# A change to a kernel

A Trainium2 kernel in raw Bass. Each change is traced through the code before it is run; then its result is given, and at the end why.

## The inputs

From the reference program:

~~~python
D_MODEL = 1024
BATCH = 1
SEQ = 256
DEPTH = 1
FOURIER_GROUPS = 4
FOURIER_GROUP_DIM = 128
D_FOURIER = FOURIER_GROUPS * FOURIER_GROUP_DIM
D_CONV = D_MODEL
CONV_WIDTH = 3
N_BRANCHES = 2
D_IN_PROJ = D_FOURIER + 3 * D_CONV + N_BRANCHES * D_MODEL
N_EXPERTS = 16
EC_CAPACITY = 2
D_EXPERT = 2048
N_MOD = 6
RMS_EPS = 1e-6
HEAD_DIM = 64
NSA_HEADS = 8
NSA_KV_GROUPS = 2
NSA_HPG = NSA_HEADS // NSA_KV_GROUPS
NSA_WIDTH = NSA_HEADS * HEAD_DIM
NSA_KV_WIDTH = NSA_KV_GROUPS * HEAD_DIM
CMP_LEN = 32
CMP_STRIDE = 16
CMP_HIDDEN = 2 * HEAD_DIM
SLC_BLOCK = 64
SLC_TOPN = 16
WINDOW = 512
MOBA_HEADS = 8
MOBA_WIDTH = MOBA_HEADS * HEAD_DIM
MOBA_BLOCK = 256
MOBA_TOPK = 3
TOTAL_HEADS = NSA_HEADS + MOBA_HEADS
Q_CHUNK = 32
COL_WIDTHS = (NSA_WIDTH, 6 * NSA_KV_WIDTH, 3 * NSA_HEADS, NSA_WIDTH, 3 * MOBA_WIDTH, MOBA_WIDTH, 2 * D_MODEL)
IN_COLS = NSA_WIDTH + 6 * NSA_KV_WIDTH + 3 * NSA_HEADS + NSA_WIDTH + 3 * MOBA_WIDTH + MOBA_WIDTH + 2 * D_MODEL
DEPTH_3 = 2
def setup_inputs(seed=0):
    out = dict(first_inputs(seed))
    for name, value in second_inputs(seed + 1).items():
        if name != "x":
            out[name + "_2"] = value
    for name, value in third_inputs(seed + 2).items():
        if name != "x":
            out[name + "_3"] = value
    return out
def setup_inputs(seed=0):
    import zlib
    import numpy as np
    out = dict(_drawn_inputs(seed))
    spreads = {}
    factors = {'g_norm_mix': 3.807,
     'b_gate': 8.0,
     'g_norm_moe': 5.534,
     'b_router': 8.0,
     'cmp_pe_k_2': 8.0,
     'na_rpb_3': 6.211,
     'diff_lambda_3': 6.296,
     'diff_subln_3': 2.78,
     'mla_q_norm_3': 8.0,
     'mla_kv_norm_3': 8.0}
    for name, (base, spread) in spreads.items():
        noise = np.random.default_rng([zlib.crc32(name.encode()), seed]).standard_normal(out[name].shape)
        drawn = base * np.exp(spread * noise) if base else spread * noise
        out[name] = __import__('jax').numpy.asarray(drawn.astype(out[name].dtype))
    for name, factor in factors.items():
        out[name] = (out[name] * factor).astype(out[name].dtype)
    return out
~~~

## The kernel

This version passes the check below. Parts that the changes do not touch are left out, as marked.

~~~python
import math
from contextlib import ExitStack
import numpy as np
import concourse.bass as bass
from concourse import mybir
ALU = mybir.AluOpType
ACT = mybir.ActivationFunctionType
AX_X = mybir.AxisListType.X
F32 = mybir.dt.float32
F32R = mybir.dt.float32r
P = 128
T = 256
TT = T // P
D = 1024
KT = D // P
EPS = 1e-6
NE = 16
CAP = 2 * T // NE
# ... lines 19 to 25 left out
HD = 64
# ... lines 27 to 45 left out
def build_constants():
# ... lines 47 to 66 left out
    c["slots"] = np.tile(np.arange(CAP) - 999.0, (P, 4))
# ... lines 68 to 72 left out
    mult = sum(((np.abs(rel) <= w // 2) & (rel % d == 0)).astype(np.int64) for w, d in NDIL)
    add = np.zeros((P, REL))
# ... lines 75 to 77 left out
    at, pos = {}, 0
    for n in names:
        at[n] = (pos, c[n].shape[1])
# ... lines 81 to 86 left out
    return kept, at, dft, np.concatenate([hot, add], axis=1).astype(np.float32)
def slope(i):
    return float(np.float32(2.0 ** (-8.0 * (i + 1) / NHEAD)))
def names(prefix, n):
    return [f"{prefix}{i}" for i in range(n)]
# ... lines 92 to 95 left out
def with_ada(pieces):
    out = []
    for n in pieces:
        out.append(n)
        if n in ADA_AFTER:
            out.append(f"ada{ADA_AFTER[n]}")
# ... lines 102 to 108 stand in the diff
          + names("mA", 4) + names("mB", 4) + names("yt", 4)
          + ["wa0", "wa1", "wb0", "wb1", "wa2", "wa3", "wb2", "wb3"] + names("wo2_", 4))
AT = {n: i for i, n in enumerate(PIECES)}
LP = (names("n4_", 4) + ["cq", "ckv", "qa0", "cqT", "ckvT", "ka0"] + names("uq", 2) + names("ukv", 2) + ["va0"]
      + names("qm", 2) + names("km", 2) + ["qb0", "kb0", "vb0", "qc0", "kc0", "vc0"] + names("mix", 4) + names("wo3_", 4)
      + names("n5_", 4) + names("gu", 22) + names("down", 4))
assert len(AT) == len(PIECES)
# ... lines 116 to 124 left out
UNITS += names("wf", 2) + names("wc", 2) + names("wo", 2)
# ... lines 126 to 130 left out
L3 = names("win", 6) + names("wo", 2) + names("gu", 11) + names("dn", 6)
L3AT = {n: i for i, n in enumerate(L3)}
assert len(L3) % RING == 0
# ... lines 134 to 230 left out
def program(nc, a, cst_at, out):
    with ExitStack() as ctx:
        def sb(name, cols, parts=P):
            return ctx.enter_context(nc.sbuf_tensor(name, [parts, cols], F32))[:, :]
        def sem(name):
            return ctx.enter_context(nc.semaphore(name))
# ... lines 237 to 252 left out
        psum = ctx.enter_context(nc.psum_tensor("psum", [P, 8, 512], F32))[:, :, :]
        def K(name):
            o, n = cst_at[name]
            return cst[:, o:o + n]
        def R(at, kt, c=2):
            return arena_r[:, at:at + c * kt * T].rearrange("p (c k t) -> p c k t", c=c, k=kt)
        ident, ones = K("ident"), K("ones")
# ... lines 260 to 276 left out
        ga_at = pl.at
        gaT = pl(KT * T).rearrange("p (k t) -> p k t", k=KT)
# ... lines 279 to 292 left out
        wr = top(KT * 32).rearrange("p (k e) -> p k e", k=KT)
        brow = top(NE)
        assert pl.at <= ARENA - KT * 32 - NE
        early = Place(ga_at)
# ... lines 297 to 299 left out
        assert early.at <= ga_at + KT * T
        xn1 = vT.rearrange("p k t -> p (k t)").rearrange("p (t d) -> p t d", t=TT)
        mtmp = uf.rearrange("p t n -> p (t n)")
        pm = Place(base1)
        xn2 = pm(TT * D).rearrange("p (t d) -> p t d", t=TT)
        xTm = pm(KT * T).rearrange("p (k t) -> p k t", k=KT)
        gate_y = pm(T)
        sel = pm(TT * CAP).rearrange("p (t c) -> p t c", t=TT)
        rep = pm(TT * P).rearrange("p (t n) -> p t n", t=TT)
        selT = pm(T)
        xg = pm(T)
        xs_e = pm(KT * CAP).rearrange("p (j c n) -> p j c n", j=4, c=2)
        xeT = pm(KT * CAP).rearrange("p (k c) -> p k c", k=KT)
        routing = Place(pm.at)
        hT = pm(4 * P).rearrange("p (s n) -> p s n", s=4)
        sil = pm(512)
        gu = pm(512)
        lgp = routing(T)
        work = routing(T)
        mk = routing(T)
        cnt = routing(T)
        lg = routing(TT * NE).rearrange("p (t e) -> p t e", t=TT)
        ex = routing(TT * NE).rearrange("p (t e) -> p t e", t=TT)
        top8 = routing(8)
# ... lines 324 to 333 stand in the diff
        p2.at = 3 * D
        qaT = p2(4 * T).rearrange("p (k t) -> p k t", k=4)
        yR = R(3 * D, KT)
# ... lines 337 to 341 left out
        assert wide.at <= p2.at
# ... lines 343 to 369 left out
        p3.at = 3 * D
# ... lines 371 to 392 left out
        p3.at = act_end
        t5b = p3(8 * TT * T).rearrange("p (h t n) -> p h t n", h=8, t=TT)
        pj.at = p3.at
# ... lines 396 to 403 left out
        neghalf = small(2)
        mod = small(48)
        Am, Bm, Af = small(8), small(8), small(8)
        ssq, rstd = small(2), small(2)
        ssq4 = small(8)
# ... lines 409 to 421 left out
        spare = small(NJ3)
        lamcur, jratio = small(1), small(1)
        wmin, wrec = (small(TT * 8).rearrange("p (t h) -> p t h", t=TT) for _ in range(2))
# ... lines 425 to 436 left out
        g_ready = sem("g_ready")
        g_free = [sem(f"g_free{i}") for i in range(4)]
        in_x, in_cst, in_vec, in_b1 = sem("in_x"), sem("in_cst"), sem("in_vec"), sem("in_b1")
        in_moe = sem("in_moe")
        consts_set = sem("consts_set")
        n_sq, n_ms, n_rstd, n_xn = sem("n_sq"), sem("n_ms"), sem("n_rstd"), sem("n_xn")
# ... lines 443 to 447 left out
        conv_done = sem("conv_done")
        z_done = sem("z_done")
        x1_done = sem("x1_done")
# ... lines 451 to 457 stand in the diff
        e_y, e_sc, e_acc = (sem(n) for n in ("e_y", "e_sc", "e_acc"))
        x3_done = sem("x3_done")
        g3_ready = sem("g3_ready")
# ... lines 461 to 463 left out
        p_step, x3_both = sem("p_step"), sem("x3_both")
# ... lines 465 to 486 left out
        def chunk(blk, c):
            _, n, kt, width, c0, cols, at, _ = (CH1, CH2, CH3)[blk][c]
# ... lines 489 to 504 left out
        def piece(eng, i, l=None):
            if l is None:
                eng.wait_ge(g_ready, i + 1)
            else:
                eng.wait_ge(g3_ready, l * LPN + (i + 1))
        def bank_free(eng, i, l=None):
            if i >= 4:
                if l is None:
                    eng.wait_ge(g_free[i % 4], i // 4)
                else:
                    eng.wait_ge(g3_free[i % 4], l * BANK3[i % 4] + i // 4)
        def taken(eng, *idx, l=None):
            for i in sorted({i % 4: i for i in sorted(idx)}.values()):
                if l is None:
                    eng.wait_ge(g_free[i % 4], i // 4 + 1)
                else:
                    eng.wait_ge(g3_free[i % 4], l * BANK3[i % 4] + (i // 4 + 1))
        def G(i):
            return psum[:, i % 4, :]
# ... lines 524 to 545 left out
        class High(Splitter):
            def split(self, c, i):
# ... lines 548 to 558 left out
                w, high, _ = chunk(blk, c)
                k = halves(blk, c)[i]
                nc.scalar.copy(high[:, k, :], w[:, k, :]).then_inc(c_high[blk], 1)
# ... lines 562 to 570 left out
        def job3(j, l):
# ... lines 572 to 579 left out
            bias = nab[:, h, t, :] if kind == "na" else t5b[:, h + 4 * (kind == "dil"), t, :]
            return dict(q=q3[:, 2 * (kind == "diff") + h // 2, qs], k=kp, widths=[P] * TT,
                        bias=bias, v=[v3[:, b, i, h * HD:h * HD + HD] for i in range(TT)],
# ... lines 583 to 601 left out
        def _(sp):
            sp.dma_start(cst, a["c_kept"]).then_inc(in_cst, 16)
            def unit(n, *moves):
                if n >= RING:
                    sp.wait_ge(g_ready, LAST[n - RING] + 1)
# ... lines 607 to 622 left out
            for i in range(11):
                win(i)
                if i == 0:
# ... lines 626 to 630 left out
                    for c in range(2):
                        sp.dma_start(wr.rearrange("p (j c) e -> p j c e", c=2)[:, :, c, 0:NE],
                                     a["w_router"].rearrange("l (j p c) e -> p (l j) c e", p=P, c=2)[:, :, c, :]).then_inc(in_moe, 16)
                    sp.dma_start(brow, a["b_router"].partition_broadcast(P).squeeze(1)).then_inc(in_moe, 16)
                    sp.dma_start(gbc, a["g_final"].unsqueeze(0).partition_broadcast(P).squeeze(1)).then_inc(in_moe, 16)
# ... lines 636 to 657 left out
            for i in free + [RING]:
# ... lines 659 to 665 left out
                sp.wait_ge(g_ready, LAST[prev] + 1)
# ... lines 667 to 681 left out
            def unit2(name, *moves):
                n = U2AT[name]
                if n < RING:
                    last = max(i for i in range(UPE) if moe_slot(1, i) == n)
                    sp.wait_ge(e_unit, (NE - 1) * UPE + last + 1)
                else:
                    sp.wait_ge(g_ready, LAST2[n - RING] + 1)
# ... lines 689 to 712 left out
            for l in range(LAYERS):
                def unit3(name, *moves):
                    n = L3AT[name]
                    if n < RING and l == 0:
                        prev = max(m for m in LAST2 if m % RING == n)
                        sp.wait_ge(g_ready, LAST2[prev] + 1)
# ... lines 719 to 762 left out
        def _(pool):
            nc.gpsimd.memset(neghalf, -0.5).then_inc(consts_set, 1)
# ... lines 765 to 768 left out
            nc.gpsimd.memset(wr.rearrange("p k e -> p (k e)"), 0.0).then_inc(consts_set, 1)
# ... lines 770 to 778 left out
            def root_of_quarters():
                quarters = ssq4.rearrange("p (t h) -> p t h", t=TT)
                step(nc.gpsimd.tensor_tensor(pair4, quarters[:, :, 0:2], quarters[:, :, 2:4], ALU.add))
                for t in range(TT):
                    o = sum_and_eps(rstd[:, t:t + 1], pair4[:, t, 0:1], pair4[:, t, 1:2])
                step(o)
                return root(rstd)
            def entry_roots(n):
                for t in range(TT):
                    pool.wait_ge(x4_sq, n * 4 + 2 * (t + 1))
                    step(sum_and_eps(rstd[:, t:t + 1], ssq4[:, 2 * t:2 * t + 1], ssq4[:, 2 * t + 1:2 * t + 2]))
                    root(rstd[:, t:t + 1]).then_inc(n3_rstd, 1)
            pool.wait_ge(n_sq, TT)
            step(nc.gpsimd.tensor_scalar(rstd, ssq, EPS, None, ALU.add))
            pool.wait_ge(consts_set, 1)
            root(rstd).then_inc(n_rstd, 1)
# ... lines 795 to 804 left out
            pool.dma_start(na_rep.rearrange("r (q n) -> r q n", q=GRID_W),
                           na_row.unsqueeze(1).broadcast_to([56, GRID_W, NAREL])).then_inc(rel_na, 16)
            pool.wait_ge(rel_st, 16)
            pool.dma_start(t5_rep[:, 0:P * REL].rearrange("r (q n) -> r q n", q=P),
                           t5_row.unsqueeze(1).broadcast_to([8, P, REL])).then_inc(rel_rep, 16)
# ... lines 810 to 816 stand in the diff
                o = nc.gpsimd.tensor_copy(gate_y[rows_, :], gate_f[rows_, T * j:T * j + T])
            o.then_inc(gate_y_set, 1)
            pool.wait_ge(e_sel, 1)
# ... lines 820 to 824 left out
            for t in range(TT):
                for h in range(8):
                    o = nc.gpsimd.tensor_scalar(bwide[:, t, h, 0:NCMP], K("cmpdist")[:, 16 * t:16 * t + NCMP],
# ... lines 828 to 830 left out
            step(nc.gpsimd.tensor_scalar(rstd, ssq, EPS, None, ALU.add))
            step(nc.gpsimd.tensor_scalar(eps2, rstd, EPS, None, ALU.mult))
# ... lines 833 to 836 left out
            step(root(rstd))
            for t in range(TT):
                nc.gpsimd.tensor_scalar(x[:, t, :], mixn[:, t, :], rstd[:, t:t + 1], None, ALU.mult).then_inc(x3_done, 1)
# ... lines 840 to 853 left out
            root_of_quarters().then_inc(n_rstd, 1)
# ... lines 855 to 863 left out
            for l in range(LAYERS):
# ... lines 865 to 875 left out
                if l + 1 == LAYERS:
                    pool.wait_ge(n3_xn, LAYERS * 4)
                    pool.dma_start(gbc, a["final_norm_3"].unsqueeze(0).partition_broadcast(P).squeeze(1)).then_inc(in_fin, 16)
                entry_roots(l + 1)
        @block.scalar
        def _(act):
            def square(junk, src, total):
                return nc.scalar.activation(junk, src, ACT.Square, scale=1.0 / math.sqrt(D), accum_out=total)
# ... lines 884 to 891 left out
            def high_turned(i, d, l=None):
                piece(act, i, l)
                nc.scalar.copy(d, G(i).rearrange("p (k t) -> p k t", k=2)).then_inc(y_hi, 1)
# ... lines 895 to 915 left out
            def ada_part(u):
# ... lines 917 to 920 left out
                nc.scalar.copy(part[:, p % 2, :], G(i)).then_inc(g_free[i % 4], 1)
            act.wait_ge(v_cols, 1)
            act.wait_ge(consts_set, 2)
            nc.scalar.activation(csil[:, :, 0:1], vec1[:, 64:72].unsqueeze(2), ACT.Silu).then_inc(c_act, 1)
            act.wait_ge(in_x, 16)
            for t in range(TT):
                square(xn1[:, t, :], x[:, t, :], ssq[:, t:t + 1]).then_inc(n_sq, 1)
            act.wait_ge(lam_s, 1)
            nc.scalar.activation(lamexp, lamsum, ACT.Exp).then_inc(lam_e, 1)
# ... lines 930 to 933 left out
            for i in (AT["uf0"], AT["uf1"]):
# ... lines 935 to 937 left out
                nc.scalar.copy(uf[:, :, 256 * h:256 * h + 256],
                               G(i).rearrange("p (t n) -> p t n", t=TT)).then_inc(g_free[i % 4], 1)
            for g in range(4):
                i = AT[f"dfta{g}"]
                piece(act, i)
                nc.scalar.copy(Bcs[:, g, :], G(i)).then_inc(g_free[i % 4], 1)
            for nm, dstT in (("v", vT), ("b", bT)):
                for h in range(4):
# ... lines 946 to 948 left out
                    nc.scalar.copy(dstT[:, 2 * h:2 * h + 2, :],
                                   G(i).rearrange("p (k t) -> p k t", k=2)).then_inc(g_free[i % 4], 1)
# ... lines 951 to 956 left out
            for b, (nm, dstT) in enumerate((("ga", gaT), ("gb", gbT))):
                for h in range(4):
# ... lines 959 to 961 left out
                    for m in range(2):
                        k = 2 * h + m
                        o = nc.scalar.activation(dstT[:, k, :], G(i)[:, m * T:m * T + T], ACT.Sigmoid,
                                                 bias=vec1[:, 96 + 8 * b + k:97 + 8 * b + k])
                    o.then_inc(g_free[i % 4], 1)
                    if f"{nm}{h}" in ADA_AFTER:
                        ada_part(ADA_AFTER[f"{nm}{h}"])
# ... lines 969 to 994 stand in the diff
                act.wait_ge(e_unit, e * UPE + 4)
                nc.scalar.activation(sil, psum[:, 0, :], ACT.Silu).then_inc(e_sil, 1)
                act.wait_ge(e_hTp, e + 1)
                nc.scalar.copy(hT.rearrange("p s n -> p (s n)"), psum[:, 3, :]).then_inc(e_hT, 1)
            for t in range(TT):
                act.wait_ge(e_acc, (NE - 1) * TT + t + 1)
                square(xn3[:, t, :], x[:, t, :], ssq[:, t:t + 1]).then_inc(x2_sq, 1)
            for t in range(TT):
                act.wait_ge(xg_done, t + 1)
                square(xn2[:, t, :], mixn[:, t, :], ssqg[:, t:t + 1]).then_inc(x2_sq, 1)
# ... lines 1005 to 1007 left out
            def take(name, d, func=ACT.Copy, scale=1.0, src=None, l=None):
# ... lines 1009 to 1011 left out
                free = g_free if l is None else g3_free
                return nc.scalar.activation(d, src, func, scale=scale).then_inc(free[i % 4], 1)
# ... lines 1014 to 1016 left out
            for h in range(2):
                high.ahead(C2AT[f"qa{h}"])
                take(f"qa{h}", qaT[:, 2 * h:2 * h + 2, :], scale=-SC, src=two)
# ... lines 1020 to 1038 left out
            o.then_inc(g_free[i % 4], 1)
# ... lines 1040 to 1046 left out
            o.then_inc(g_free[i % 4], 1)
# ... lines 1048 to 1053 left out
            def probs_of(n, J, turned, used, probs, base=0, pbuf=pbuf):
# ... lines 1055 to 1060 left out
                nc.scalar.copy(d, psum[0:w[0], 6, 0:len(w) * P]).then_inc(probs, 1)
            act.wait_ge(x3_done, TT)
            for kind, n, *rest in PLAN2:
# ... lines 1064 to 1073 left out
                if kind == "wide":
                    t = rest[0]
                    if n == "scores":
                        act.wait_ge(q_min, t + 1)
                        nc.scalar.activation(swide[:, t, :, 0:NCMP], swide[:, t, :, 0:NCMP], ACT.Exp,
                                             scale=-1.0).then_inc(q_exp, 1)
                    elif n == "turn":
                        act.wait_ge(q_t, t + 1)
                        nc.scalar.copy(pwide[:, t, :], psum[:, 6 + t, 0:P]).then_inc(q_p, 1)
# ... lines 1083 to 1088 left out
                elif n[:2] == "kb":
# ... lines 1090 to 1093 left out
                    o.then_inc(g_free[i % 4], 1)
# ... lines 1095 to 1117 left out
            def entry_squares(n):
                for q in range(4):
                    t, c = q // 2, slice(512 * (q % 2), 512 * (q % 2) + 512)
                    act.wait_ge(x4_done, n * 4 + (q + 1))
                    square(mix[:, t, c], x[:, t, c], ssq4[:, q:q + 1]).then_inc(x4_sq, 1)
# ... lines 1123 to 1205 left out
        def _(pe):
            def mm(o, l, r, s=True, e=True):
                return nc.tensor.matmul(o, l, r, start=s, stop=e)
            def unit(n):
                pe.wait_ge(w_ready[n % RING], landed(n))
            def ready(o, l):
                return o.then_inc(g_ready if l is None else g3_ready, 1)
# ... lines 1213 to 1260 left out
            def turn_x(first, src, l=None, normed=None, at=0):
                for h in range(4):
                    bank_free(pe, first + h, l)
                for t, h in [(t, 2 * b + h) for b in range(2) for t in range(TT) for h in range(2)]:
                    if normed is not None and h == 0:
                        pe.wait_ge(normed, at + (t + 1))
                    i = first + h
                    for m in range(2):
                        k = 2 * h + m
                        o = nc.tensor.transpose(G(i)[:, m * T + t * P:m * T + t * P + P],
                                                src[:, t, k * P:k * P + P], ident)
                    if t == TT - 1:
                        ready(o, l)
# ... lines 1274 to 1278 left out
            nc.tensor.transpose(psum[:, 5, 128:206], vrow[0:78, 1, :], ident[0:78, 0:78]).then_inc(v_used, 1)
            pe.wait_ge(in_rel, 48)
            mm(psum[0:8, 7, :], t5tab[0:32, :], t5hot[0:32, :]).then_inc(v_used, 1)
            pe.wait_ge(rel_src, 1)
            pe.wait_ge(c_act, 1)
            def mod_second(u):
# ... lines 1285 to 1293 left out
                else:
# ... lines 1295 to 1297 left out
                    mm(psum[:, 6 + r % 2, :], ones, part[:, ADA_AT[u] % 2, :]).then_inc(mod_mm, 1)
            def mod_first(u):
# ... lines 1300 to 1306 left out
                o.then_inc(g_ready, 1)
# ... lines 1308 to 1315 left out
            pe.wait_ge(n_xn, 1)
# ... lines 1317 to 1321 left out
            for g in range(4):
                i = AT[f"dfta{g}"]
                bank_free(pe, i)
                for k in range(TT):
                    o = mm(G(i), uf[:, k, g * P:g * P + P], dfts[:, k, :], k == 0, k == 1)
                o.then_inc(g_ready, 1)
            for h in range(2):
                i = AT[f"dftb{h}"]
                bank_free(pe, i)
                for m in range(2):
                    g = 2 * h + m
                    taken(pe, AT[f"dfta{g}"])
                    for c in range(2):
                        o = mm(G(i)[:, m * T:m * T + T], dftg[:, c, :], Bcs[:, g, c * T:c * T + T], c == 0, c == 1)
                o.then_inc(g_ready, 1)
# ... lines 1337 to 1344 left out
                    prior = f"{nm}{h}"
            taken(pe, AT["dftb0"], AT["dftb1"])
            for h in range(4):
                cols3(AT[f"wf{h}"], 0, f"wf{h}", (fmR[:, 0], fmR[:, 1]))
# ... lines 1349 to 1365 stand in the diff
            bank_free(pe, i)
            taken(pe, AT["rt"])
            for t in range(TT):
                o = mm(G(i)[:, t * NE:t * NE + NE], lgp[:, t * P:t * P + P], K("fold")[:, 0:NE])
            o.then_inc(g_ready, 1)
            pe.wait_ge(r_prob, 1)
            i = AT["pt"]
            bank_free(pe, i)
            for t in range(TT):
                o = nc.tensor.transpose(G(i)[0:NE, t * P:t * P + P], prob[:, t, :], ident)
            o.then_inc(g_ready, 1)
            pe.wait_ge(r_sel, 1)
            i = AT["pm"]
            bank_free(pe, i)
            for t in range(TT):
                o = nc.tensor.transpose(G(i)[:, t * NE:t * NE + NE], cnt[0:NE, t * P:t * P + P], ident[0:NE, 0:NE])
            o.then_inc(g_ready, 1)
            taken(pe, *range(AT["rt"], AT["pm"] + 1))
# ... lines 1384 to 1393 left out
            def expert(e):
                pe.wait_ge(e_sel, e + 1)
# ... lines 1396 to 1408 left out
                for i in range(8):
                    w = landed_e(e, i).rearrange("p (k c) -> p k c", k=2)
                    for k in range(2):
                        kk = 2 * (i % 4) + k
                        for j in range(4):
                            o = mm(psum[32 * j:32 * j + 32, i // 4, :], xeT[:, kk, :], w[:, k, 512 * j:512 * j + 512],
# ... lines 1415 to 1417 left out
                for s in range(4):
                    o = nc.tensor.transpose(psum[:, 3, s * P:s * P + P], gu[:, s * P:s * P + P], ident)
# ... lines 1420 to 1422 left out
                for q in range(4):
                    w = landed_e(e, 8 + q).rearrange("p (k c) -> p k c", k=4)
                    for s in range(4):
                        for j in range(4):
                            o = mm(psum[32 * j:32 * j + 32, 2, 0:T], hT[:, s, 32 * q:32 * q + 32],
# ... lines 1428 to 1431 left out
                    pe.wait_ge(e_acc, e * TT)
                for t in range(TT):
                    for j in range(4):
# ... lines 1435 to 1440 stand in the diff
            turn_x(AT["n3_0"], xn3, normed=n_xn, at=2)
            def unit2(n):
                pe.wait_ge(w2_ready[n % RING], landed2(n))
# ... lines 1444 to 1452 left out
            bank_free(pe, i)
            pe.wait_ge(kb_done, 1)
            for c in range(2):
                w = W(U2AT["w1"], 16, P, 2048 * c)
                for l in range(4):
                    for j in range(4):
                        o = mm(G(i)[32 * j:32 * j + 32, c * P:c * P + P], kb2[:, c, 4 * l + j, :], w[:, 4 * l + j, :],
                               l == 0, l == 3)
            o.then_inc(g_ready, 1)
            rows3(AT["za0"], 1, "za0", xs)
            i = AT["hk"]
            bank_free(pe, i)
            taken(pe, AT["hp"])
            for c in range(2):
                o = mm(G(i)[:, 32 * c:32 * c + 32], hkp[:, c * P:c * P + P], K("fold"))
            o.then_inc(g_ready, 1)
# ... lines 1469 to 1473 left out
            mm(G(i)[:, 0:2 * NCMP], w[:, 0:P], hk[:, 0, 0:2 * NCMP]).then_inc(g_ready, 1)
            i = AT["vcn"]
            bank_free(pe, i)
            mm(G(i)[:, 0:HD], hkw.rearrange("p h n -> p (h n)"), w[:, P:P + HD]).then_inc(g_ready, 1)
            def scores(j, J, s_, m_, base=0):
                if j >= 2:
                    pe.wait_ge(m_, base + (j - 1))
                mm(psum[:, 4 + j % 2, 0:sum(J["widths"])], J["q"], J["k"]).then_inc(s_, 1)
# ... lines 1482 to 1501 left out
            for kind, n, *rest in PLAN2:
                if kind == "wide":
# ... lines 1504 to 1510 left out
                    elif n == "turn":
                        pe.wait_ge(q_norm, t + 1)
                        nc.tensor.transpose(psum[:, 6 + t, 0:P], swide[:, t, :, :].rearrange("p h n -> p (h n)"),
                                            ident).then_inc(q_t, 1)
                    else:
                        pe.wait_ge(q_p, TT)
                        taken(pe, AT["vcn"])
                        mm(psum[:, 7 - t, :], pwide[:, t, :], vwide.rearrange("p h n -> p (h n)")).then_inc(q_o, 1)
# ... lines 1519 to 1538 left out
            for h in range(4):
# ... lines 1540 to 1548 left out
                o.then_inc(g_ready, 1)
# ... lines 1550 to 1652 left out
        def _(dve):
# ... lines 1654 to 1661 left out
            def modulated(first, A, B):
                for h in range(4):
# ... lines 1664 to 1671 left out
                    parts(d, xs, slice(2 * h, 2 * h + 2)).then_inc(g_free[i % 4], 1)
            def low_rows(first, A, done, l=None):
                for h in range(4):
# ... lines 1675 to 1678 left out
                        o = v.scalar_tensor_tensor(xR[:, 1, k, :], G(i)[:, m * T:m * T + T], A[:, k:k + 1],
                                                   xR[:, 0, k, :].bitcast(F32), ALU.mult, ALU.subtract)
                    o.then_inc((g_free if l is None else g3_free)[i % 4], 1)
            def low_turned(i, d, ks, done, l=None):
# ... lines 1683 to 1696 stand in the diff
            dve.wait_ge(v_used, 1)
            v.tensor_copy(vec1, psum[:, 5, 0:112])
            v.drain()
            by_pair = psum[:, 5, 256:280].rearrange("p (c j) -> p j c", c=2)
# ... lines 1701 to 1708 left out
            lr = lamraw.rearrange("p l (a b n) -> p l a b n", a=2, b=2)
            for l in range(LAYERS):
                v.tensor_tensor(lamprod[:, l, :, :], lr[:, l, :, 0, :], lr[:, l, :, 1, :], ALU.mult)
# ... lines 1712 to 1718 stand in the diff
            v.drain()
            for l in range(LAYERS):
                v.tensor_scalar(lamneg[:, l:l + 1], lamneg[:, l:l + 1], -LAM_INIT[l], None, ALU.add)
# ... lines 1722 to 1726 left out
            v.tensor_tensor(mod[:, 0:16], psum[:, 4, 0:16], vec1[:, 0:16], ALU.add)
            v.drain()
            v.scalar_tensor_tensor(Am, mod[:, 8:16], 1.0, vec1[:, 48:56], ALU.add, ALU.mult)
# ... lines 1730 to 1733 left out
            modulated(AT["n1_0"], Am, mod[:, 0:8])
# ... lines 1735 to 1737 left out
            for h in range(2):
                i = AT[f"dftb{h}"]
                piece(dve, i)
                parts(pair(G(i)), (fmR[:, 0], fmR[:, 1]), slice(2 * h, 2 * h + 2)).then_inc(g_free[i % 4], 1)
# ... lines 1742 to 1747 left out
            for h in range(4):
# ... lines 1749 to 1755 left out
                v.tensor_tensor(cv[:, 2 * h:2 * h + 2, 1:T + 1], pair(G(i)), vT[:, 2 * h:2 * h + 2, :],
                                ALU.mult).then_inc(g_free[i % 4], 1)
# ... lines 1758 to 1771 left out
            for nm in ("ga", "gb"):
                for h in range(4):
                    low.ahead(C1AT[f"{nm}{h}"])
                    if f"{nm}{h}" == "gb1":
# ... lines 1776 to 1778 left out
                        v.tensor_tensor(mod[:, 24:40], psum[:, 4, 24:40], vec1[:, 24:40], ALU.add)
                        v.drain()
                        v.scalar_tensor_tensor(Af, mod[:, 32:40], 1.0, vec1[:, 56:64], ALU.add, ALU.mult)
            for nm, gate in (("wf", gaT), ("wc", gbT)):
                for h in range(4):
                    i = AT[f"{nm}{h}"]
                    piece(dve, i)
                    if h == 0:
                        for j in range(4):
                            taken(dve, AT[("ga" if nm == "wf" else "gb") + str(j)])
                    g = gate[:, 2 * h:2 * h + 2, :]
                    v.tensor_tensor(g, pair(G(i)), g, ALU.mult).then_inc(g_free[i % 4], 1)
                    if nm == "wc":
                        v.drain()
                        z = gaT[:, 2 * h:2 * h + 2, :]
# ... lines 1794 to 1797 left out
            for h in range(4):
                i = AT[f"wo{h}"]
                low.ahead(C1AT[f"wo{h}"])
                piece(dve, i)
                c = slice(256 * h, 256 * h + 256)
                mt = mtmp[:, 512 * (h % 2):512 * (h % 2) + 512].rearrange("p (t n) -> p t n", t=TT)
                v.tensor_tensor(mt, G(i).rearrange("p (t n) -> p t n", t=TT),
# ... lines 1805 to 1827 stand in the diff
            dve.wait_ge(r_exp, TT)
            v.reciprocal(rrec, rsum)
            v.drain()
            for t in range(TT):
                o = v.tensor_scalar(prob[:, t, :], ex[:, t, :], rrec[:, t:t + 1], None, ALU.mult)
# ... lines 1833 to 1844 stand in the diff
            v.tensor_tensor_scan(cnt[0:NE, :], mk[0:NE, :], mk[0:NE, :], 0.0, ALU.add, ALU.bypass)
            v.drain()
            v.scalar_tensor_tensor(cnt[0:NE, :], mk[0:NE, :], -1000.0, cnt[0:NE, :], ALU.mult, ALU.add).then_inc(r_sel, 1)
            for t in range(TT):
                v.tensor_copy(pp[:, 0:NE, t, 1], prob[:, t, :])
# ... lines 1850 to 1863 stand in the diff
                for t in range(TT):
                    o = v.tensor_scalar(rep[:, t, :], K("slots"), cur[:, 2 * t:2 * t + 1], cur[:, 2 * t + 1:2 * t + 2],
                                        ALU.is_equal, ALU.mult)
                o.then_inc(e_rep, 1)
# ... lines 1868 to 1873 left out
                chosen(e + 1)
# ... lines 1875 to 1887 left out
            for t in range(TT):
                dve.wait_ge(x3_both, t + 1)
                v.tensor_scalar(xn3[:, t, :], mixn[:, t, :], rboth[:, t:t + 1], None, ALU.mult).then_inc(n_xn, 1)
# ... lines 1891 to 1895 left out
            def doubled(name, d):
# ... lines 1897 to 1901 left out
                o.then_inc(g_free[i % 4], 1)
# ... lines 1903 to 1908 left out
            o.then_inc(g_free[i % 4], 1)
# ... lines 1910 to 1927 left out
            v.tensor_copy(hkp, G(i)[:, 0:2 * P]).then_inc(g_free[i % 4], 1)
# ... lines 1929 to 1937 left out
            v.tensor_tensor(vwide, G(i)[:, 0:HD].unsqueeze(1).broadcast_to([P, 8, HD]),
                            K("pick").unsqueeze(2).broadcast_to([P, 8, HD]), ALU.mult).then_inc(g_free[i % 4], 1)
# ... lines 1940 to 1961 left out
            def least(j, J, s_, t_, m_, base=0, sbuf=sbuf, t_need=None):
# ... lines 1963 to 1968 left out
                if "dist" in J:
                    v.scalar_tensor_tensor(sbuf[:, b, 0:nk], J["dist"], J["slope"], scored, ALU.mult, ALU.add)
                    v.drain()
                    v.tensor_reduce(jmin[:, b:b + 1], sbuf[:, b, 0:nk], AX_X, ALU.min).then_inc(m_, 1)
                elif J["bias"] is None:
                    v.tensor_copy(sbuf[:, b, 0:nk], scored)
                    v.tensor_reduce(jmin[:, b:b + 1], scored, AX_X, ALU.min).then_inc(m_, 1)
                else:
                    v.memset(spare[:, j:j + 1], 0.0)
                    v.tensor_tensor_reduce(sbuf[:, b, 0:nk], scored, J["bias"], 1.0, 3e38,
                                           ALU.add, ALU.min, jmin[:, b:b + 1]).then_inc(m_, 1)
# ... lines 1980 to 2029 left out
            for q in range(2):
                for nm, gate in (("wa", mAT), ("wb", mBT)):
                    for h in (2 * q, 2 * q + 1):
# ... lines 2033 to 2037 left out
                        v.tensor_tensor(g, pair(G(i)), g, ALU.mult).then_inc(g_free[i % 4], 1)
# ... lines 2039 to 2053 left out
            def entry(n, t):
# ... lines 2055 to 2057 left out
                if n < LAYERS:
                    v.tensor_scalar(mix[:, t, :], x[:, t, :], rstd[:, t:t + 1], None, ALU.mult).then_inc(n3_xn, 1)
# ... lines 2060 to 2064 left out
            for h in range(4):
# ... lines 2066 to 2069 left out
                v.tensor_tensor(mixn[:, :, c], G(i).rearrange("p (t n) -> p t n", t=TT),
                                gbc[:, c].unsqueeze(1).broadcast_to([P, TT, 256]), ALU.mult).then_inc(g_free[i % 4], 1)
            v.drain()
            dve.wait_ge(x3_done, TT)
            dve.wait_ge(n_rstd, 3)
# ... lines 2075 to 2087 left out
            def head_squares():
# ... lines 2089 to 2091 left out
                v.tensor_reduce(hstat[:, 0:8], hsq.rearrange("p t h n -> p (t h) n"), AX_X, ALU.add).then_inc(d_sq, 1)
# ... lines 2093 to 2101 left out
            for l in range(LAYERS):
# ... lines 2103 to 2201 left out
                for t in range(TT):
                    v.tensor_scalar(mix[:, t, :], x[:, t, :], rstd[:, t:t + 1], None, ALU.mult).then_inc(n3_xn, 1)
                low_rows(LAT["n5_0"], Af, 4 + l * 8 + 4, l)
                low.ahead(C3AT["wo3_3"])
                for i in range(11):
# ... lines 2207 to 2210 left out
                    v.tensor_tensor(temp(i), pair(G(n)), pair(silu[i % 2]), ALU.mult).then_inc(g3_free[n % 4], 1)
# ... lines 2212 to 2239 left out
    arrays.update(c_kept=kept, c_dft=dft, c_rel=rel)
# ... lines 2241 to 2246 left out
~~~

## The check

Each version is built for the chip and then run in the instruction-level simulator with its race detector on. The run must end, and the outputs must be finite and agree with the reference within bounds. A version can fail by a data race, a semaphore race, a deadlock, NaN or inf, wrong values, a read of memory that it has not written, or a refusal by the build. The simulator fills memory that was never written with NaN and refuses most reads of bytes that still belong to an earlier tile.

## Change 1, to the kernel above

~~~diff
--- before.py
+++ after.py
@@ -102,7 +102,7 @@
     return out
 PIECES = ([f"ada{u}" for u in ADA_FIRST] + names("n1_", 4) + names("uf", 2) + names("dfta", 4) + names("dftb", 2)
           + with_ada(names("v", 4) + names("b", 4) + names("c", 4) + names("ga", 4) + names("gb", 4))
-          + names("wf", 4) + names("wc", 4) + names("wo", 4) + names("n2_", 4)
+          + names("wf", 4) + names("wc", 4) + ["wo0", "wo1", "n2_0", "wo2", "n2_1", "wo3", "n2_2", "n2_3"]
           + ["rt", "lg", "pt", "pm"]
           + names("n3_", 4) + names("qa", 2) + ["kc", "ks", "vs", "kw", "vw", "hp", "za0", "hk", "za1", "kcT", "vcn"]
           + names("qb", 2) + names("kb", 2) + names("vb", 2) + names("zb", 2)
@@ -324,10 +324,13 @@
         assert routing.at <= pm.at
         ysb = pm(T)
         prob = pm(TT * NE).rearrange("p (t e) -> p t e", t=TT)
+        wrb = pm(KT * NE).rearrange("p (k e) -> p k e", k=KT)
+        wrsum = pm(NE)
         pp = pm((NE + 1) * 4).rearrange("p (e t c) -> p e t c", e=NE + 1, t=TT)
         cur = pm(4)
         ahead_at = ARENA - KT * 32 - NE - 2 * SLOT
-        assert pm.at <= ahead_at
+        sqjunk = gaT[:, 4:8, :]
+        assert pm.at <= min(ahead_at, ga_at + 4 * T)
         e_ahead = [arena[:, ahead_at:ahead_at + SLOT], arena[:, ahead_at + SLOT:ahead_at + 2 * SLOT], x_moe]
         p2 = Place(D)
         zA = p2(D).rearrange("p (t n) -> p t n", t=TT)
@@ -451,7 +454,7 @@
         r_lg, r_exp, r_prob, r_sel = sem("r_lg"), sem("r_exp"), sem("r_prob"), sem("r_sel")
         e_rep, e_gath, e_xe, e_selTp, e_selT = (sem(n) for n in ("e_rep", "e_gath", "e_xe", "e_selTp", "e_selT"))
         e_sel, e_xg, e_xeTp = sem("e_sel"), sem("e_xg"), sem("e_xeTp")
-        x1_sq = sem("x1_sq")
+        x1_sq, wr_set, r_base = sem("x1_sq"), sem("wr_set"), sem("r_base")
         gate_y_set, x2_sq, xg_done, w_sq = sem("gate_y_set"), sem("x2_sq"), sem("xg_done"), sem("w_sq")
         x4_sq, xm_sq, n_hi, y_hi = sem("x4_sq"), sem("xm_sq"), sem("n_hi"), sem("y_hi")
         e_sil, e_gu, e_hTp, e_hT = (sem(n) for n in ("e_sil", "e_gu", "e_hTp", "e_hT"))
@@ -810,7 +813,7 @@
             pool.wait_ge(rel_na, 16 * 10)
             pool.wait_ge(x1_sq, 4)
             root_of_quarters().then_inc(n_rstd, 1)
-            pool.wait_ge(n_xn, 2)
+            pool.wait_ge(n_rstd, 2)
             pool.wait_ge(mod_done, 4)
             for j in range(4):
                 rows_ = slice(32 * j, 32 * j + 32)
@@ -969,26 +972,32 @@
             for nm in ("wf", "wc", "wo"):
                 for h in range(4):
                     high.ahead(C1AT[f"{nm}{h}"])
-            act.wait_ge(n_rstd, 1)
-            act.wait_ge(n_xn, 1)
+            def turned_piece(h):
+                i = AT[f"n2_{h}"]
+                piece(act, i)
+                nc.scalar.copy(xTm[:, 2 * h:2 * h + 2, :], G(i).rearrange("p (k t) -> p k t", k=2)).then_inc(g_free[i % 4], 1)
             for h in range(4):
+                if h >= 1:
+                    turned_piece(h - 1)
+                if h >= 2:
+                    nc.scalar.drain()
                 act.wait_ge(x1_done, h + 1)
                 c = slice(256 * h, 256 * h + 256)
                 for t in range(TT):
-                    o = square(xn1[:, t, c], x[:, t, c], ssq4[:, 4 * t + h:4 * t + h + 1])
+                    o = square(sqjunk[:, 2 * (h % 2) + t, :], x[:, t, c], ssq4[:, 4 * t + h:4 * t + h + 1])
                 o.then_inc(x1_sq, 1)
-            for h in (1, 3):
-                i = AT[f"n2_{h}"]
-                piece(act, i)
-                for m in range(2):
-                    k = 2 * h + m
-                    o = nc.scalar.activation(xTm[:, k, :], G(i)[:, m * T:m * T + T], ACT.Identity,
-                                             bias=mod[:, 24 + k:25 + k], scale=Af[:, k:k + 1])
-                o.then_inc(g_free[i % 4], 1)
+            nc.scalar.activation(spare[:, 0:2], neghalf, ACT.Exp)
             act.wait_ge(r_lg, 1)
             for t in range(TT):
                 nc.scalar.activation(ex[:, t, :], lg[:, t, :], ACT.Exp, bias=negmax[:, t:t + 1],
                                      accum_out=rsum[:, t:t + 1]).then_inc(r_exp, 1)
+            act.wait_ge(n_rstd, 2)
+            act.wait_ge(x1_done, 4)
+            for t in range(TT):
+                o = nc.scalar.activation(xn2[:, t, :].rearrange("p (j c n) -> p j c n", j=4, c=2),
+                                         x[:, t, :].rearrange("p (j n c) -> p j c n", j=4, c=2), ACT.Copy,
+                                         scale=rstd[:, t:t + 1])
+            o.then_inc(n_xn, 1)
             with act.Fori(0, NE) as e:
                 act.wait_ge(e_gath, e + 1)
                 nc.scalar.copy(xg, psum[:, 3, 0:T]).then_inc(e_xg, 1)
@@ -1349,17 +1358,29 @@
             pe.wait_ge(conv_done, 4)
             for h in range(4):
                 cols3(AT[f"wc{h}"], 0, f"wc{h}", (convH, convL))
+            def turn_piece(h):
+                pe.wait_ge(x1_done, h + 1)
+                i = AT[f"n2_{h}"]
+                bank_free(pe, i)
+                for m in range(2):
+                    for t in range(TT):
+                        o = nc.tensor.transpose(G(i)[:, m * T + t * P:m * T + t * P + P],
+                                                x[:, t, 256 * h + m:256 * h + 256:2], ident)
+                o.then_inc(g_ready, 1)
             for h in range(4):
                 rows3(AT[f"wo{h}"], 0, f"wo{h}", xs, counted=z_done if h == 0 else None)
-            pe.wait_ge(n_xn, 2)
-            turn_x(AT["n2_0"], xn2)
-            taken(pe, *range(AT["n2_0"], AT["n2_0"] + 4))
-            pe.wait_ge(in_moe, 16 * 4)
+                if h >= 1:
+                    turn_piece(h - 1)
+            pe.wait_ge(wr_set, 1)
+            mm(psum[:, 5, 0:NE], ones, wrsum).then_inc(r_base, 1)
+            turn_piece(3)
             i = AT["rt"]
             bank_free(pe, i)
             for m in range(2):
                 for j in range(4):
                     k = 4 * m + j
+                    if k % 2 == 0:
+                        taken(pe, AT[f"n2_{k // 2}"])
                     o = mm(G(i)[32 * j:32 * j + 32, 0:T], wr[:, k, :], xTm[:, k, :], m == 0, m == 1)
             o.then_inc(g_ready, 1)
             i = AT["lg"]
@@ -1435,6 +1456,7 @@
                         o = mm(psum[:, 4 + j, t * T:t * T + T], selT[32 * j:32 * j + 32, t * P:t * P + P],
                                ysb[32 * j:32 * j + 32, :])
                 o.then_inc(e_sc, 1)
+            pe.wait_ge(n_xn, 2)
             expert(0)
             with pe.Fori(1, NE) as e:
                 expert(e)
@@ -1683,14 +1705,10 @@
                 dve.wait_ge(y_hi, done)
                 v.tensor_tensor(d[:, 1, ks, :], pair(G(i)), d[:, 0, ks, :].bitcast(F32),
                                 ALU.subtract).then_inc((g_free if l is None else g3_free)[i % 4], 1)
-            def normed(k, xn):
-                dve.wait_ge(n_rstd, k + 1)
+            def normed(xn):
+                dve.wait_ge(n_rstd, 1)
                 for t in range(TT):
-                    d, src = xn[:, t, :], x[:, t, :]
-                    if k == 1:
-                        d = d.rearrange("p (j c n) -> p j c n", j=4, c=2)
-                        src = src.rearrange("p (j n c) -> p j c n", j=4, c=2)
-                    o = v.tensor_scalar(d, src, rstd[:, t:t + 1], None, ALU.mult)
+                    o = v.tensor_scalar(xn[:, t, :], x[:, t, :], rstd[:, t:t + 1], None, ALU.mult)
                 o.then_inc(n_xn, 1)
             def pair(ap):
                 return ap.rearrange("p (k t) -> p k t", k=2)
@@ -1712,7 +1730,7 @@
                 v.tensor_scalar(subg[:, l, :], subg[:, l, :], 1.0 - LAM_INIT[l], None, ALU.mult)
             v.drain()
             v.tensor_reduce(lamsum, lamprod.rearrange("p l c n -> p (l c) n"), AX_X, ALU.add).then_inc(lam_s, 1)
-            normed(0, xn1)
+            normed(xn1)
             dve.wait_ge(lam_e, 1)
             for l in range(LAYERS):
                 v.tensor_tensor(lamneg[:, l:l + 1], lamexp[:, 2 * l + 1:2 * l + 2], lamexp[:, 2 * l:2 * l + 1], ALU.subtract)
@@ -1805,23 +1823,27 @@
                                 gate_m[:, c].unsqueeze(1).broadcast_to([P, TT, 256]), ALU.mult).then_inc(g_free[i % 4], 1)
                 v.drain()
                 v.tensor_tensor(x[:, :, c], x[:, :, c], mt, ALU.add).then_inc(x1_done, 1)
-            normed(1, xn2)
-            for h in (0, 2):
-                i = AT[f"n2_{h}"]
-                piece(dve, i)
-                for m in range(2):
-                    k = 2 * h + m
-                    o = v.tensor_scalar(xTm[:, k, :], G(i)[:, m * T:m * T + T], Af[:, k:k + 1], mod[:, 24 + k:25 + k],
-                                        ALU.mult, ALU.add)
-                o.then_inc(g_free[i % 4], 1)
+                if h == 0:
+                    dve.wait_ge(in_moe, 16 * 4)
+                    v.tensor_tensor(wrb, wr[:, :, 0:NE], mod[:, 24:32].unsqueeze(2).broadcast_to([P, KT, NE]), ALU.mult)
+                    v.drain()
+                    v.tensor_reduce(wrsum, wrb.rearrange("p k e -> p e k"), AX_X, ALU.add)
+                    v.tensor_tensor(wr[:, :, 0:NE], wr[:, :, 0:NE], Af.unsqueeze(2).broadcast_to([P, KT, NE]), ALU.mult)
+                    v.drain().then_inc(wr_set, 1)
+            dve.wait_ge(r_base, 1)
+            v.tensor_tensor(brow, psum[:, 5, 0:NE], brow, ALU.add)
+            i = AT["n2_3"]
+            piece(dve, i)
+            v.tensor_copy(xTm[:, 6:8, :], pair(G(i))).then_inc(g_free[i % 4], 1)
             i = AT["rt"]
             piece(dve, i)
             v.tensor_copy(lgp, G(i)[:, 0:T]).then_inc(g_free[i % 4], 1)
             i = AT["lg"]
             piece(dve, i)
-            dve.wait_ge(in_moe, 16 * 4)
-            v.tensor_tensor(lg, G(i)[:, 0:TT * NE].rearrange("p (t e) -> p t e", t=TT),
-                            brow.unsqueeze(1).broadcast_to([P, TT, NE]), ALU.add).then_inc(g_free[i % 4], 1)
+            dve.wait_ge(n_rstd, 2)
+            for t in range(TT):
+                o = v.scalar_tensor_tensor(lg[:, t, :], G(i)[:, t * NE:t * NE + NE], rstd[:, t:t + 1], brow, ALU.mult, ALU.add)
+            o.then_inc(g_free[i % 4], 1)
             v.drain()
             v.tensor_reduce(negmax, lg, AX_X, ALU.max, negate=True).then_inc(r_lg, 1)
             v.memset(pp.rearrange("p e t c -> p (e t c)"), 0.0)
@@ -1833,12 +1855,14 @@
             o.then_inc(r_prob, 1)
             i = AT["pt"]
             piece(dve, i)
-            v.tensor_copy(work[0:NE, :], G(i)[0:NE, 0:T]).then_inc(g_free[i % 4], 1)
-            for _ in range(CAP // 8):
+            for r in range(CAP // 8):
+                left = G(i)[0:NE, 0:T] if r == 0 else work[0:NE, :]
                 v.drain()
-                v.max(top8[0:NE, :], work[0:NE, :])
+                v.max(top8[0:NE, :], left)
                 v.drain()
-                v.match_replace(work[0:NE, :], top8[0:NE, :], work[0:NE, :], -1.0)
+                o = v.match_replace(work[0:NE, :], top8[0:NE, :], left, -1.0)
+                if r == 0:
+                    o.then_inc(g_free[i % 4], 1)
             v.drain()
             v.tensor_scalar(mk[0:NE, :], work[0:NE, :], 0.0, None, ALU.is_lt)
             v.drain()
@@ -1850,14 +1874,19 @@
             i = AT["pm"]
             piece(dve, i)
             v.tensor_copy(pp[:, 0:NE, :, 0], G(i)[:, 0:TT * NE].rearrange("p (t e) -> p e t", t=TT)).then_inc(g_free[i % 4], 1)
+            def selected(ranks):
+                for t in range(TT):
+                    o = v.tensor_scalar(sel[:, t, :], K("slots")[:, 0:CAP], ranks[:, 2 * t:2 * t + 1], None, ALU.is_equal)
+                o.then_inc(e_sel, 1)
             def chosen(e):
                 v.drain()
                 v.tensor_copy(cur, pp.rearrange("p e t c -> p (e t c)")[:, bass.ds(e * 4, 4)])
                 v.drain()
-                for t in range(TT):
-                    o = v.tensor_scalar(sel[:, t, :], K("slots")[:, 0:CAP], cur[:, 2 * t:2 * t + 1], None, ALU.is_equal)
-                o.then_inc(e_sel, 1)
-            chosen(0)
+                selected(cur)
+            v.drain()
+            selected(pp[:, 0, :, :].rearrange("p t c -> p (t c)"))
+            v.tensor_copy(cur, pp[:, 0, :, :].rearrange("p t c -> p (t c)"))
+            v.drain()
             dve.wait_ge(gate_y_set, 1)
             per_k = [t.rearrange("p (j c) -> p j c", j=4).unsqueeze(3).broadcast_to([P, 4, 2, CAP]) for t in (Af, mod[:, 24:32])]
             with dve.Fori(0, NE) as e:
~~~

### Trace

1. Hunks in order.
- `PIECES`: `n2_0..2` are interleaved with `wo`. The positions are wo0 +0, wo1 +1, n2_0 +2, wo2 +3, n2_1 +4, wo3 +5, n2_2 +6, n2_3 +7, rt +8, lg +9. The bank is `i % 4`.
- Space: new `wrb` (128 columns) and `wrsum` (16), `sqjunk = gaT[:, 4:8, :]`, a tighter assert.
- New semaphores `wr_set` and `r_base`.
- Pool: the wait `n_xn >= 2` becomes `n_rstd >= 2`.
- Act: loses `n_rstd 1` and `n_xn 1`. It copies `n2_0..2` into `xTm`, squares into `sqjunk`, runs a dummy Exp into `spare`, and writes `xn2`.
- PE: `turn_piece` transposes raw `x`. A matmul goes to bank 5, `taken` moves into the `rt` loop, and `n_xn 2` is waited before `expert(0)`.
- DVE: `normed` is simplified; `wrb`, `wrsum`, `wr` scaling and a `brow` update are added; `n2_3` is copied; `lg` is scaled by `rstd`; top-k round 0 reads PSUM; `selected` reads `pp` directly.

2. Does the bank protocol deadlock? `bank_free(i)` waits for piece i−4 to be freed.
- n2_0 waits on wc2, wo2 on wc3, n2_1 on wo0, wo3 on wo1, n2_2 on n2_0, n2_3 on wo2, rt on n2_1, lg on wo3.
- The PE order is wo0, wo1, n2_0, wo2, n2_1, wo3, the base matmul, n2_3. `turn_piece(h-1)` at h=3 puts n2_2 after wo3, before the base matmul. This matches `PIECES`, so `g_ready` counts hold.
- `turn_piece(0)` needs `x1_done 1`, given by DVE after wo0.
- Act runs all `high.ahead` calls for `wo` before any `turned_piece`. n2_0 is first needed free at n2_2, after wo3 has been issued, so no split waits on it.
- `wr_set` comes at DVE h=0, and `r_base` precedes DVE's `piece(n2_3)`.
- `r_lg` needs `n_rstd 2`, which needs `x1_sq 4`, given by act before its `r_lg` wait. No cycle forms.

3. Can two increments meet one `g_free` wait? Frees per bank: wo0 (DVE), n2_1 (act), rt (DVE). Each piece is produced only after the previous one on its bank was freed, so the increments form a chain. `taken(n2_k)` is unambiguous.

4. The router arithmetic.
- `wr` row index is `256j + 2p + c` with k = 2j + c. The new transposes read `x[:, t, 256*h+m : 256*h+256 : 2]`, which is feature 256h + 2p + m at k = 2h + m, 128 elements. This matches.
- The logit is rstd·Σ x·(Af·wr) + Σ shift·wr + b.
- `wrsum` sums over k, and the `ones` matmul sums over partitions into all 128 rows.
- `wrb` uses the unscaled `wr`: it is read before the drain and scaled after.
- Columns 16:32 of `wr` stay zero, and `fold` is linear, so applying `rstd[:, t]` per token partition afterwards is valid.
- `x` is read as a strided fp32 SBUF operand. That is legal, since it is a later-dim element step.

5. The early `xTm` writes: what lies under them?
- `xn2` occupies base1+0..2047 and `xTm` base1+2048..4095.
- The write to `xTm[:, 0:2]` now happens after `piece(n2_0)`, which follows wo1 on the PE, while wo2 and wo3 are still pending.
- Those pending pieces read `xs` and `mtmp` (`uf`) and `gate_m`. The placement lines 260–276 and 279–292 are left out.
- The diff bounds `pm.at <= ga_at + 4*T`, so `pm` may cover `gaT[:, 0:4]`. That part was last read by DVE before `x1_done 1`, which precedes n2_0.
- Overlap with `uf` cannot be shown from the printed lines. If `uf` lay in the `xTm` range, DVE's `mt` writes at h=2,3 would be unordered against act's copies.

6. `wrb` and `wrsum` are written at DVE h=0, near the end of `pm`. Earlier users there include act sigmoids, PE reads and DVE reads of phase-1 tiles. DVE has waited on `piece(wo0)`, which covers earlier matmuls, as matmuls complete in program order (the Trainium skill, "TensorE: Matmul & The Clock Gate"). A `v.drain()` precedes these writes within the iteration. This closes for the printed users.

7. `sqjunk`.
- Old users of `gaT[4:8]` include act sigmoids and DVE `g` and `z` operations. All precede `x1_done 1` through DVE's drains, and act waits on `x1_done, h+1`.
- Reuse: h=0 writes slots 0,1; h=1 writes 2,3; h=2 writes 0,1 after `nc.scalar.drain()`; h=3 writes 2,3 after a drain.
- The shape is [128, 256], equal to `x[:, t, c]`.
- The dropped waits `n_rstd 1` and `n_xn 1` are implied, because DVE waited on the first and incremented the second long before `x1_done`.
- The first two slots of `e_ahead` sit from `ahead_at` on. Its loads are in unprinted lines, and the old kernel's timing for them is not visible.

8. Bank 5.
- Earlier DVE reads of bank 5 were drained before `wr_set`, so the matmul is ordered after them.
- DVE reads bank 5 after `r_base`.
- The next PE write, in the expert scatter, follows `e_sel`.
- `brow` read-after-write: it is written by `tensor_tensor` and read as the second input of the `lg` operation. No drain is written between them.
- The intervening `tensor_copy` instructions carry `g_free` increments. The PE waited on n2_3's free before rt, and DVE waits `piece(rt)` and `piece(lg)`. The chain therefore runs through the completion of later DVE instructions on a strict FIFO queue, and the Trainium skill ("VectorE: DVE Perf Modes") says one intervening op removes the staleness. The order holds.

9. `wrsum` is written by `tensor_reduce`. The `wr` scaling beside it touches other bytes, and `v.drain().then_inc(wr_set, 1)` covers both. A drain is a sound carrier for an increment (the Trainium skill, "PSUM — Partial Sum Buffer"). `wr_set` also replaces the PE's `in_moe` wait. `Af` was written at gb1, and several drains lie between.

10. The dummy Exp. `neghalf` was set under `consts_set`, which act waited on at 2. `spare[:, 0:2]` is written later by DVE `memset`, ordered through `r_exp`, an increment on later act instructions.

11. The `xn2` write.
- It follows `r_lg`, `n_rstd 2` and `x1_done 4`. PE wo reads are covered through DVE.
- The PE waits `n_xn 2` before the gather. `n_xn` 1 (DVE) precedes act's increment, and the `xn3` increments follow the experts.
- DVE's later update of `x` comes after `e_sc`.
- Act's later `square(xn2…)` is many waits later.

12. The pool wait.
- `n_rstd 2` is the pool's own completion, after `x1_sq 4`.
- `gate_y` lies at base1+4096. The old `n_xn 2` also implied all DVE phase-1 work; `x1_sq 4` follows `x1_done 4`, which gives the same cover.
- `rstd` is rewritten by the pool only after the experts.

13. Top-k round 0. `max` and `match_replace` each take one PSUM input, on partitions 0:16. The bank is freed on the `match_replace`, the last reader. `work` aliases the `routing` area; the first drain precedes its write.

14. `selected` reads `pp[:, 0]` after a drain, with columns 0 and 2 as ranks, as `cur` held before. The copy to `cur` is drained before the loop reads it.

15. Weighing. The counts, banks and arithmetic agree, and no printed line shows a certain fault. The riskiest new access is act's early `xTm` copy. It is ordered by `piece(act, i)` against wo0 and wo1 on the PE, but it depends on unprinted placement for tiles still live in DVE's part of wo1 and in wo2 and wo3. The tightened assert and the undrained `brow` read come next; the `brow` read is closed by `piece(dve, AT["lg"])`. The forecast is a pass, with a data race as the main alternative.

Verdict before the run: it passes the check (chance of passing: 62 in 100).

### Result

The version passed the check. It also gave the right result on a Trainium2 chip.

## Why change 1 passed

A near version failed with a data race:

~~~text
RaceCondition: Serialization hazard (Pool instruction with Q7 core 2 reading SBUF partitions 32-47 then Pool instruction with Q7 core 0 reading SBUF partitions 32-47): the earlier instruction is Pool instruction #29 and engine Pool is only synchronized with Pool instructions through #28 when the current instruction issues; two Q7 cores both reading, or both writing, the same 16 SBUF partitions at the same time can corrupt data and hang the Pool engine (seen on trn2 hardware). Make the Pool engine wait for the earlier instruction's completion before it issues the current one.
Earlier instruction:
[cut]
~~~

From that version to this one:

~~~diff
--- before.py
+++ after.py
@@ -814,4 +814,5 @@
             pool.wait_ge(x1_sq, 4)
             root_of_quarters().then_inc(n_rstd, 1)
+            pool.wait_ge(n_rstd, 2)
             pool.wait_ge(mod_done, 4)
             for j in range(4):
~~~

The weak place is the Pool wait in front of the `gate_y` copies. The change removed `pool.wait_ge(n_xn, 2)`, which had also ordered the copies after `root_of_quarters()`, because DVE's `normed` waited on `n_rstd` first. `pool.wait_ge(n_rstd, 2)` restores that order: the Pool's first `root(rstd)` gives 1, `root_of_quarters()` gives 2.

The near version lacks that wait and fails with two Q7 cores reading partitions 32-47. The message as printed does not name the pair. Likely #29 is the last instruction of `root_of_quarters()`, which reads `rstd` from partition 0, so core 2 takes 32-47. The later one is likely the j=1 copy of `gate_f[rows_, ...]` on `slice(32, 64)`; cores count from the operand's start partition, so core 0 takes 32-47. The j=0 copy keeps the default map. `pool.wait_ge(mod_done, 4)` does not cover #29, since Pool was synchronized only through #28.

The rule comes from the message: two Q7 cores must not read, or write, the same 16 partitions at once, whatever the bytes, so Pool must wait for the earlier instruction's completion. The hazard is real on trn2; no chip run of the near version is shown.

The trace in hindsight. The trace reached the pass without the main risk. Step 12 examined the deciding line and noted that `n_rstd 2` "is the pool's own completion", but weighed only cover for `gate_y`; the Q7 hazard at start partition 32 went unseen.

Step 2 holds as a whole, but one list in it is incomplete: "The PE order is wo0, wo1, n2_0, wo2, n2_1, wo3, the base matmul, n2_3" omits n2_2, which follows wo3; the next sentence repairs it.

One sentence of step 8 is false: "The PE waited on n2_3's free before rt"; `taken(pe, n2_3)` comes at k=6, inside the `rt` loop. It still precedes rt's `g_ready`, so the `brow` chain holds.

Steps 5, 6 and 7 rested on left-out placement and load lines; the clean run settles the `xTm`, `wrb` and `sqjunk` doubts for the checker.

To carry over. When a wait in front of Pool instructions is removed or replaced, check whether it also implied completion of the preceding Pool instruction. This matters where the next operands start at a different partition from the earlier ones, since a different Q7 core then serves the same 16 partitions.
